# A change to a kernel

A Trainium2 kernel in raw Bass. Each change is traced through the code before it is run; then its result is given, and at the end why.

## The inputs

From the reference program:

~~~python
D_MODEL = 1024
BATCH = 1
SEQ = 512
DEPTH = 2
N_MIXERS = 2
RWKV_HEAD_SIZE = 64
RWKV_HEADS = D_MODEL // RWKV_HEAD_SIZE
DECAY_LORA = 64
AAA_LORA = 64
GATE_LORA = 160
GN_EPS = 64e-5
N_SHIFT_BRANCHES = 6
POOL_WINDOWS = (2, 4, 8, 16)
POOL_GROUPS = 4
POOL_GROUP_WIDTH = D_MODEL // POOL_GROUPS
PEER_HEADS = 8
N_KEYS = 128
N_EXPERTS = N_KEYS * N_KEYS
PEER_TOPK = 16
PEER_DK = 256
PEER_DK_HALF = PEER_DK // 2
PEER_BLOCK = 128
ALPHA = (2 * DEPTH) ** 0.25
BETA = (8 * DEPTH) ** -0.25
LN_EPS = 1e-5
N_MOD = 6
kernel_name = 'hybrid_rwkv7_pool_peer_deepnorm_adaln'
_drawn_inputs = setup_inputs
def setup_inputs(seed: int = 0) -> dict:
    key = jax.random.key(seed)
    ks = list(jax.random.split(key, 32))
    D = D_MODEL
    n_rwkv = (DEPTH + 1) // 2
    n_pool = DEPTH // 2
    H, N = RWKV_HEADS, RWKV_HEAD_SIZE
    return {
        'x': _normal(ks[0], (BATCH, SEQ, D), 1.0),
        'c': _normal(ks[1], (BATCH, D), 1.0),
        'ada_w': _normal(ks[2], (DEPTH, D, N_MOD * D), D ** -0.5),
        'ada_b': _normal(ks[3], (DEPTH, N_MOD * D), 0.02),
        'ln_g': 1.0 + _normal(ks[4], (DEPTH, 2, D), 0.05),
        'ln_b': _normal(ks[5], (DEPTH, 2, D), 0.02),
        'rw_mu': jax.random.uniform(ks[6], (n_rwkv, N_SHIFT_BRANCHES, D), jnp.float32),
        'rw_w_rkv': _normal(ks[7], (n_rwkv, 3, D, D), D ** -0.5),
        'rw_w0': jax.random.uniform(ks[8], (n_rwkv, D), jnp.float32, -6.0, -1.0),
        'rw_w1': _normal(ks[9], (n_rwkv, D, DECAY_LORA), 0.5 * D ** -0.5),
        'rw_w2': _normal(ks[10], (n_rwkv, DECAY_LORA, D), 0.5 * DECAY_LORA ** -0.5),
        'rw_a0': _normal(ks[11], (n_rwkv, D), 0.1),
        'rw_a1': _normal(ks[12], (n_rwkv, D, AAA_LORA), D ** -0.5),
        'rw_a2': _normal(ks[13], (n_rwkv, AAA_LORA, D), AAA_LORA ** -0.5),
        'rw_g1': _normal(ks[14], (n_rwkv, D, GATE_LORA), D ** -0.5),
        'rw_g2': _normal(ks[15], (n_rwkv, GATE_LORA, D), GATE_LORA ** -0.5),
        'rw_k_k': 0.85 + _normal(ks[16], (n_rwkv, D), 0.05),
        'rw_k_a': 1.0 + _normal(ks[17], (n_rwkv, D), 0.05),
        'rw_r_k': _normal(ks[18], (n_rwkv, H, N), 0.1),
        'rw_lnx_g': 1.0 + _normal(ks[19], (n_rwkv, D), 0.05),
        'rw_lnx_b': _normal(ks[20], (n_rwkv, D), 0.02),
        'rw_w_o': _normal(ks[21], (n_rwkv, D, D), BETA * D ** -0.5),
        'pl_w_in': _normal(ks[22], (n_pool, D, D), D ** -0.5),
        'pl_w_grp': _normal(ks[23], (n_pool, POOL_GROUPS, POOL_GROUP_WIDTH, POOL_GROUP_WIDTH), POOL_GROUP_WIDTH ** -0.5),
        'pl_scale': 1.0 + _normal(ks[24], (n_pool, D), 0.1),
        'pl_w_out': _normal(ks[25], (n_pool, D, D), BETA * D ** -0.5),
        'pe_w_q': _normal(ks[26], (DEPTH, D, PEER_HEADS * PEER_DK), D ** -0.5),
        'pe_keys': _normal(ks[27], (DEPTH, PEER_HEADS, 2, N_KEYS, PEER_DK_HALF), PEER_DK_HALF ** -0.5),
        'pe_u': _normal(ks[28], (DEPTH, N_EXPERTS, D), D ** -0.5),
        'pe_v': _normal(ks[29], (DEPTH, N_EXPERTS, D), BETA),
    }
def setup_inputs(seed=0):
    import zlib
    import numpy as np
    out = dict(_drawn_inputs(seed))
    spreads = {}
    factors = {'rw_w1': 2.95, 'rw_w2': 3.056, 'rw_a0': 3.197, 'rw_lnx_g': 3.126, 'rw_lnx_b': 4.54}
    for name, (base, spread) in spreads.items():
        noise = np.random.default_rng([zlib.crc32(name.encode()), seed]).standard_normal(out[name].shape)
        drawn = base * np.exp(spread * noise) if base else spread * noise
        out[name] = __import__('jax').numpy.asarray(drawn.astype(out[name].dtype))
    for name, factor in factors.items():
        out[name] = (out[name] * factor).astype(out[name].dtype)
    return out
~~~

## The kernel

This version passes the check below. Parts that the changes do not touch are left out, as marked.

~~~python
from contextlib import ExitStack
import concourse.bass as bass
from concourse import mybir
F32 = mybir.dt.float32
F32R = mybir.dt.float32r
U32 = mybir.dt.uint32
ALU = mybir.AluOpType
ACT = mybir.ActivationFunctionType
AX = mybir.AxisListType
P = 128
HEAD = 64
TOPK = 16
POOL_WINDOWS = (2, 4, 8, 16)
DEPTH = 2
# ... lines 15 to 17 left out
N_MOD = 6
# ... lines 19 to 21 left out
    def __init__(self, eng, sem, per=0):
        self.eng, self.sem, self.per, self.base, self.n, self.turn = eng, sem, per, 0, 0, None
# ... lines 24 to 41 left out
def signals(nc, ctx, prefix, made, last):
    def sem(name):
        made.append(nc.alloc_semaphore(prefix + name))
        return made[-1]
# ... lines 46 to 48 left out
    if last:
        ctx.callback(end)
    return sem
class Arena:
    def __init__(self, nc, prefix, offset, end):
        self.nc, self.prefix, self.offset, self.end = nc, prefix, offset, end
    def __call__(self, name, shape, dtype=F32):
# ... lines 56 to 60 left out
        assert self.offset <= self.end, f"{self.prefix}_{name} ends at {self.offset} of {self.end}"
# ... lines 62 to 64 left out
FIRST_MODS = 2
BESIDE_PRODUCTS = DEPTH * N_MOD - FIRST_MODS
# ... lines 67 to 69 left out
HALF_P = P // 2
def scan_views(held):
    at, views = 0, {}
    for name, n in (("masks", 4 * P), ("sums", 2 * P), ("eye", HALF_P), ("pairs", HALF_P), ("levels", SCAN_LEVELS * HALF_P),
                    ("spread", 8 * P)):
        views[name] = held[:, at:at + n]
        at += n
    return views
def turn_x(pe, const, x_sb, banks, x_loaded, x_turned, h_made):
    TT, KT = x_sb.shape[1], x_sb.shape[2] // P
    for k in range(KT):
        if k >= 2:
            pe.wait_ge(h_made, k - 1)
        for t in range(TT):
            if k == 0 and x_loaded is not None:
                pe.wait_ge(x_loaded[t], 16)
            mm = pe.transpose(banks[k % 2][:, t * P:(t + 1) * P], x_sb[:, t, k * P:(k + 1) * P], const["ident"][:])
        mm.then_inc(x_turned, 1)
def modulate(nc, dve, const, layer, which, banks, hT, at, x_turned, h_made):
    KT, S = hT.shape[1], 512
    for k in range(KT):
        dve.wait_ge(x_turned, k + 1)
        col = (layer * N_MOD + which) * KT + k
        shift, scale = const["modT"][:, col:col + 1], const["modT"][:, col + KT:col + KT + 1]
        nc.vector.tensor_scalar(hT[:, k, at:at + S], banks[k % 2][:, 0:S], scale, shift, ALU.mult,
                                ALU.add).then_inc(h_made, 1)
def phase_rwkv_products(nc, made, const, arena, rw, xT, p, cols_in, const_in, heads_in, scan_in, ada, mod_rows):
    with ExitStack() as ctx:
        sem = signals(nc, ctx, "rwp_", made, False)
        KT, S = xT.shape[1], xT.shape[2]
        D = KT * P
        TT = S // P
        HALF = D // 2
        DL, AL, GL = p["w1"].shape[1], p["a1"].shape[1], p["g1"].shape[1]
        GR = GL - P
        NH = D // HEAD
        modT, ones = const["modT"], const["ones"]
        cols = const["cols"]
        cond, biasT, raw = const["cond"], cols[:, AT_BIAS:COLS], const["mod_raw"]
        hT = arena("hT", [P, KT, S + 1])
        xs = arena("xs", [P, 2, KT, S])
        OWN, MORE = KT, TT
        w_own = arena("w", [P, OWN, D])
        w = [w_own[:, n] for n in range(OWN)] + [rw["s"][:, n] for n in range(MORE)]
        tw, ta, tg = arena("tw", [DL + 1, S]), arena("ta", [P, S]), arena("tg", [P, 2, S])
        sq, sig, mu1 = arena("sq", [P, 2, S]), arena("sig", [P, KT]), arena("mu1", [P, 48])
        mod_acc, to_sum, bias1 = arena("mod_acc", [P, D]), arena("to_sum", [P, KT, NH]), arena("bias1", [P, 2 * KT])
        held = rw["held"]
        w1 = held[:, 0:KT * DL].rearrange("p (k e) -> p k e", e=DL)
        a1 = held[:, KT * DL:KT * (DL + AL)].rearrange("p (k e) -> p k e", e=AL)
        g1 = held[:, KT * (DL + AL):KT * (DL + AL + GL)].rearrange("p (k e) -> p k e", e=GL)
        NF = 4
        first_w = [rw[n][:].rearrange("p k s -> p (k s)")[:, 2 * D * b:2 * D * b + 2 * D].rearrange("p (m k q) -> p m k q", m=2, q=P)
                   for n in ("kT", "aT") for b in range(2)]
        first_acc = [sq[:, b, 0:2 * P].rearrange("p (m q) -> p m q", q=P) for b in range(2)]
# ... lines 125 to 133 stand in the diff
        first_sums = [b[:, 0:2 * KT].rearrange("p (m k) -> p m k", k=KT) for b in (mod_bank, norm_bank)]
        cols_loaded, const_loaded, held_loaded = sem("cols_loaded"), sem("const_loaded"), sem("held_loaded")
        x_loaded = [sem(f"x{k}_loaded") for k in range(KT)]
        sig_made, cond_made, mu1_made = sem("sig"), sem("cond"), sem("mu1")
        first_loaded = [sem(f"first{n}_loaded") for n in range(NF)]
        first_step, first_summed = sem("first_step"), sem("first_summed")
# ... lines 140 to 145 stand in the diff
        part_made, xs_made, product_done, evacuated = sem("part_made"), sem("xs_made"), sem("product_done"), sem("evacuated")
        ta_padded = sem("ta_padded")
        sq_made, norm_step, norm_max, norm_root = sem("sq"), sem("norm_step"), sem("norm_max"), sem("norm_root")
        R0, K0, V0 = 0, KT, 2 * KT
        TW = V0 + RING
        V6 = TW + 1
        S0 = V6 + KT - RING
        TG = S0 + 2 * TT
        GA = TG + 2
        TA = GA + TT
        GB = TA + 1
        A0 = GB + TT
        END = A0 + KT
        xs_order = (0, 1, 2, 3, 5, 4)
        slot_of = {0: 0, 1: 1, 2: 0, 3: 1, 5: 1, 4: 0}
        free_after = {2: K0, 3: V0, 5: TW + 1, 4: S0}
        mods_after = {1: 2, 2: 4, 3: 3, 4: 1}
        assert sum(mods_after.values()) == BESIDE_PRODUCTS
# ... lines 164 to 167 left out
        def w_at(n, k):
            at = KT * n + k
            return at % (OWN + MORE), 16 * (at // (OWN + MORE) + 1)
        block = ctx.enter_context(nc.Block())
        @block.sync
        def _(sp):
            def load_first(k):
                if k >= NF:
                    sp.wait_ge(first_step, KT * (k - NF + 1))
                for m in range(2):
                    sp.dma_start(first_w[k % NF][:, m].rearrange("p k q -> p (k q)"), ada[m, k]).then_inc(first_loaded[k % NF], 16)
# ... lines 179 to 184 stand in the diff
            for k in range(KT):
                if k + 1 < KT:
                    load_first(k + 1)
                sp.dma_start(hT[:, k, 1:S + 1], xT[:, k]).then_inc(x_loaded[k], 16)
                load_w(0, k)
# ... lines 190 to 192 left out
            for t, name in ((w1, "w1"), (a1, "a1"), (g1, "g1")):
                sp.dma_start(t, p[name].rearrange("(k p) e -> p k e", p=P)).then_inc(lora_loaded, 16)
            sp.wait_ge(product_done, K0)
            for k in range(MORE, KT):
                load_w(1, k)
            for k in range(KT - MORE):
                load_w(2, k)
            sp.wait_ge(product_done, V0)
            for k in range(KT - MORE, KT):
# ... lines 202 to 209 stand in the diff
            sp.dma_start(mod_rows.rearrange("(m p) -> m p", p=P), raw_rows).then_inc(rows_stored, 16)
            sp.wait_ge(held_loaded, 16)
            sp.wait_ge(rows_stored, 16)
            sp.wait_ge(const_loaded, 32)
        @block.gpsimd
        def _(pool):
            nc.gpsimd.memset(ta[AL:P, :], 0.0).then_inc(ta_padded, 1)
            pool.wait_ge(first_step, KT * 6)
            for n in range(BESIDE_PRODUCTS * KT):
                ahead, slot = NM if n < NV else NG, mod_at(n)[0]
                if n >= ahead:
                    pool.wait_ge(mod_used, n - ahead + 1)
                pool.dma_start(mod_w[slot], ada[FIRST_MODS + n // KT, n % KT]).then_inc(mod_loaded[slot], 16)
        @block.vector
        def _(dve):
            v = nc.vector
            ch = Chain(dve, sem("dve"))
            v.memset(tw[DL:DL + 1, :], 1.0).then_inc(row_made, 1)
# ... lines 228 to 260 left out
            def shift_part(i, n, k):
                dve.wait_ge(h_made, k + 1)
                v.tensor_scalar(xs[:, slot_of[n], k], hT[:, k, 0:S], cols[:, n * KT + k:n * KT + k + 1], None,
                                ALU.mult).then_inc(part_made, 1)
            def own_part(i, n, k):
                dve.wait_ge(part_made, i * KT + k + 1)
                v.scalar_tensor_tensor(out=xs[:, slot_of[n], k], in0=hT[:, k, 1:S + 1], scalar=mu1[:, n * KT + k:n * KT + k + 1],
                                       in1=xs[:, slot_of[n], k], op0=ALU.mult, op1=ALU.add).then_inc(xs_made, 1)
            def add_mod(n):
                k, acc = n % KT, mod_sum[n // KT % 2]
                slot, loaded = mod_at(n)
                dve.wait_ge(mod_loaded[slot], loaded)
                if k == 0:
                    if n >= 2 * KT:
                        dve.wait_ge(mod_summed, n // KT - 1)
                    v.tensor_scalar(acc, mod_w[slot], cond[:, 0:1], None, ALU.mult).then_inc(mod_used, 1)
                else:
                    dve.wait_ge(mod_used, n)
                    v.scalar_tensor_tensor(out=acc, in0=mod_w[slot], scalar=cond[:, k:k + 1], in1=acc, op0=ALU.mult,
                                           op1=ALU.add).then_inc(mod_used, 1)
# ... lines 281 to 289 left out
            for i, n in enumerate(xs_order):
                if n in free_after:
                    dve.wait_ge(product_done, free_after[n])
# ... lines 293 to 298 left out
                if n == 3:
                    n16 = rw["n16"]
                    dve.wait_ge(norm_step, KT)
                    v.tensor_scalar(n16[:], norm_bank[0:NH, :], 1e-24, None, ALU.max).then_inc(norm_max, 1)
                for _ in range(mods_after.get(n, 0) * KT):
                    add_mod(mods)
# ... lines 305 to 311 stand in the diff
            dve.wait_ge(raw_made, 1)
            ch(v.tensor_copy(modT[:, two:], raw[:, two:]))
            for layer in range(DEPTH):
                for n in (1, 4):
                    m = layer * N_MOD + n
                    if m >= FIRST_MODS:
                        of_m = modT[:, m * KT:(m + 1) * KT]
                        ch(v.tensor_scalar(of_m, of_m, 1.0, None, ALU.add))
            dve.wait_ge(raw_turned, 1)
            v.tensor_copy(raw_rows, mod_bank[0:modT.shape[1], 0:P]).then_inc(rows_made, 1)
# ... lines 322 to 334 stand in the diff
                if k >= 2:
                    pe.wait_ge(raw_taken, k - 1)
                for m in range(2):
                    mm = pe.matmul(first_sums[k % 2][:, m, k:k + 1], first_acc[k % 2][:, m], ones[:, 0:1], start=True, stop=True)
                mm.then_inc(first_summed, 1)
            def room(n):
                if n >= RING:
                    pe.wait_ge(evacuated, n - RING + 1)
                return ring[n % RING]
            def product(width, terms):
                n = count[0]
                out = room(n)[0:width, :]
                for j, (lhsT, rhs) in enumerate(terms):
                    mm = pe.matmul(out, lhsT, rhs, start=(j == 0), stop=(j == len(terms) - 1))
                mm.then_inc(product_done, 1)
                count[0] += 1
            def term(n, k, m):
                at, _ = w_at(n, k)
                x = xs[:, slot_of[n], k]
                if n < 2:
                    return w[at][:, m * P:(m + 1) * P], x
                half, t = divmod(m, TT)
                return x[:, t * P:(t + 1) * P], w[at][:, half * HALF:(half + 1) * HALF]
            def step(n, k):
                at, loaded = w_at(n, k)
                pe.wait_ge(w_loaded[at], loaded)
                pe.wait_ge(xs_made, KT * n + k + 1)
                for m in range(RING):
                    out = room(KT * n + m) if k == 0 else ring[(KT * n + m) % RING]
                    mm = pe.matmul(out, *term(n, k, m), start=(k == 0), stop=(k == KT - 1), skip_group_check=True)
                    if k == KT - 1:
                        mm.then_inc(product_done, 1)
                        count[0] += 1
            def rest(n, m):
                product(P, [term(n, k, m) for k in range(KT)])
# ... lines 370 to 382 left out
            for k in range(KT):
                if (1, k) in sums_in:
                    sum_mod(sums_in[1, k])
# ... lines 386 to 392 left out
            sum_mod(2)
# ... lines 394 to 396 left out
            for k in range(KT):
                if (2, k) in sums_in:
                    sum_mod(sums_in[2, k])
# ... lines 400 to 402 left out
                    sum_squares(7)
            pe.wait_ge(lora_loaded, 48)
            pe.wait_ge(xs_made, 4 * KT)
            product(DL, [(w1[:, k], xs[:, slot_of[3], k]) for k in range(KT)])
            sum_mod(7)
# ... lines 408 to 414 stand in the diff
                for t in range(TT):
                    product(P, [(tw[:, t * P:(t + 1) * P], w2[:, half * HALF:(half + 1) * HALF])])
# ... lines 417 to 442 stand in the diff
                product(P, [(a2[:, m * P:(m + 1) * P], ta[:])])
            assert count[0] == END
        @block.scalar
        def _(act):
            def take(n, out, func, width=P, bias=0.0):
                act.wait_ge(product_done, n + 1)
                nc.scalar.activation(out, ring[n % RING][0:width, :], func, bias=bias).then_inc(evacuated, 1)
            def take_v(j):
# ... lines 451 to 456 stand in the diff
            act.wait_ge(cols_loaded, 16)
# ... lines 458 to 474 stand in the diff
            nc.scalar.activation(rw["n16"][:], rw["n16"][:], ACT.Sqrt).then_inc(norm_root, 1)
            for half in range(2):
# ... lines 477 to 488 stand in the diff
    return cols.unsqueeze(2).to_broadcast([P, cols.shape[1], n])
def phase_rwkv_scan(nc, made, const, arena, rw, p, D, S, w_o, w_out):
    with ExitStack() as ctx:
        sem = signals(nc, ctx, "scan_", made, True)
        KT, TT = D // P, S // P
        NH = D // HEAD
# ... lines 495 to 502 left out
        cols, ident = const["cols"], const["ident"]
        c_kk, c_ka, c_rk = cols[:, 64:72], cols[:, 72:80], cols[:, 80:88]
        held = scan_views(rw["held"])
        masks, pairs = held["masks"], held["pairs"]
        levels = held["levels"].rearrange("p (n q) -> p n q", q=H)
        n16, to_heads = rw["n16"], held["spread"][0:NH].rearrange("h (m q) -> h m q", q=P)
        half_of = [slice(0, H), slice(H, P)]
        other = [slice(H, P), slice(0, H)]
# ... lines 511 to 553 left out
        def where(K):
            return K % 2, K // 2, slice(RT * (K % 2), RT * (K % 2) + RT)
        def heads(t):
            return t.rearrange("p (h n) -> p h n", n=HEAD)
        def chunk(name, K):
            r, c, mine = where(K)
            return rw[name][:, mine, c * P:(c + 1) * P]
        def finish_y(eng, ch, K):
            r, c, mine = where(K)
            rd = slice(RD * r, RD * r + RD)
            ch(eng.tensor_tensor(heads(tb[:]), heads(rw["v"][:, c, rd]), spread(bonus[:, K % 3], HEAD), ALU.mult))
# ... lines 565 to 568 left out
            eng.tensor_tensor(rw["g"][:, c, rd], rw["g"][:, c, rd], yc[:], ALU.mult).then_inc(y_finished, 1)
# ... lines 570 to 579 left out
        def _(pool):
            g = nc.gpsimd
            ch = Chain(pool, sem("pool"))
            def prepare_keys(K):
# ... lines 584 to 586 left out
                for m in range(RT):
                    n = RT * r + m
                    ins = g.tensor_scalar(t0[:, m], rw["kT"][:, n, c * P:(c + 1) * P], c_kk[:, n:n + 1], None, ALU.mult)
# ... lines 590 to 594 left out
                    ins = g.tensor_scalar(factor[:, m], rw["aT"][:, n, c * P:(c + 1) * P], c_ka[:, n:n + 1], omka[:, n:n + 1],
                                          ALU.mult, ALU.add)
# ... lines 597 to 638 left out
                ch(v.tensor_tensor(t1[:], t0[:], chunk("aT", K), ALU.mult))
# ... lines 640 to 726 left out
        def _(act):
# ... lines 728 to 741 left out
            def take_d(K, n, s):
                act.wait_ge(d_done, STREAMS * (LV + 1) * K + STREAMS * n + (s + 1))
                mine = slice(SH * s, SH * s + SH)
                if n < LV:
                    a.activation(tt[:, :, mine], tB[s], ACT.Copy).then_inc(d_taken, 1)
# ... lines 747 to 749 left out
                a.activation(inv[H:P, mine, 0:H], tB[s][H:P, 1], ACT.Copy).then_inc(last_taken, 1)
            def round_wo(k):
                act.wait_ge(wo_loaded[k], 16)
                a.activation(w_o["hi"][:, k], w_o["raw"][:, k], ACT.Copy).then_inc(wo_rounded, 1)
# ... lines 754 to 756 left out
            def take_u(K):
                act.wait_ge(u_done, K + 1)
                a.activation(us[:], uB, ACT.Copy).then_inc(u_taken, 1)
            def take_nat(K, b):
                act.wait_ge(nat_done, 2 * K + (b + 1))
                a.activation(nat[:, b].rearrange("p m q -> p (m q)"), natB, ACT.Copy).then_inc(nat_taken, 1)
            def round(K, coming, past):
# ... lines 764 to 782 left out
                a.activation(qs[:], qB, ACT.Copy).then_inc(q_taken, 1)
                for s in range(STREAMS):
                    act.wait_ge(z6_done, STREAMS * K + (s + 1))
                    a.activation(zs[0:H, SH * s:SH * s + SH], zb[s][0:H], ACT.Copy).then_inc(z6_taken, 1)
                for s in range(STREAMS):
                    act.wait_ge(x_done, STREAMS * K + (s + 1))
                    a.activation(inv[H:P, SH * s:SH * s + SH, H:P], zb[s][H:P], ACT.Copy).then_inc(x_taken, 1)
# ... lines 790 to 801 left out
        def _(pe):
# ... lines 803 to 817 left out
            def sum_bonus(K):
# ... lines 819 to 822 left out
                for m in range(RT):
                    for h in range(2):
                        part = half_of[h]
                        mm = pe.matmul(bonB[part, 2 * m:2 * m + 2], rkp[:, m, part], rk_sum[:, RT * r + m], start=True, stop=True,
                                       skip_group_check=True)
# ... lines 828 to 836 left out
            def begin(K, s):
                pe.wait_ge(m4_made, RH * K + SH * (s + 1))
                for b in range(2):
                    pe.matmul(XY[s][:, b, 0:SH * H], identR[:], eyeR[:].rearrange("p i q -> p (i q)"), start=True, stop=False,
                              skip_group_check=True)
                pe.wait_ge(pm_made, STREAMS * K + (s + 1))
                for i in range(SH):
# ... lines 844 to 847 left out
                    for h in range(2):
                        part = half_of[h]
                        mm = pe.matmul(tB[s][other[h], 1, i], ident[part, part], pm[part, j], start=False, stop=True,
                                       skip_group_check=True)
                mm.then_inc(d_done, 1)
            def level(K, n):
                before = STREAMS * LV * K + STREAMS * n
                for s in range(STREAMS):
                    pe.wait_ge(d_taken, before + (s + 1))
                    for i in range(SH):
                        j = SH * s + i
                        for h in range(2):
                            part = half_of[h]
                            mm = pe.matmul(zb[s][other[h], i], m4[part, K % 2, j, part], tt[part, 0, j], start=True, stop=True,
                                           skip_group_check=True)
                    mm.then_inc(z_done, 1)
                for s in range(STREAMS):
                    pe.wait_ge(zs_made, before + (s + 1))
                    for i in range(SH):
                        j = SH * s + i
                        for h in range(2):
                            pe.matmul(tB[s][half_of[h], 0, i], tt[other[h], 1, j], zs[other[h], j], start=False, stop=True,
                                      skip_group_check=True)
                        for h in range(2):
                            mm = pe.matmul(tB[s][other[h], 1, i], zs[other[h], j], tt[other[h], 1, j], start=False, stop=True,
                                           skip_group_check=True)
                    mm.then_inc(d_done, 1)
            def join_lower(K):
                for s in range(STREAMS):
                    pe.wait_ge(last_taken, STREAMS * K + (s + 1))
                    for i in range(SH):
                        j = SH * s + i
                        mm = pe.matmul(zb[s][0:H, i], m4[0:H, K % 2, j, H:P], tt[0:H, 0, j], start=True, stop=True,
                                       skip_group_check=True)
# ... lines 882 to 889 left out
            def make_q(K):
# ... lines 891 to 894 left out
                for q in range(RT):
                    m = RT * r + q
                    for h in range(2):
                        pe.matmul(qB[other[h], q * P:(q + 1) * P], AR[:, m, 0, half_of[h]], state[:, m], start=True, stop=False,
                                  skip_group_check=True)
# ... lines 900 to 922 left out
            def make_y(K):
# ... lines 924 to 926 left out
                for q in range(RT):
                    m = RT * r + q
                    for h in range(2):
                        pe.matmul(yB[half_of[h], q * P:(q + 1) * P], AR[:, m, 1, half_of[h]], state[:, m], start=True, stop=False,
                                  skip_group_check=True)
                    for i in range(2):
                        j, lo = 2 * q + i, (2 * m + i) * HEAD
                        mine = slice(j * HEAD, (j + 1) * HEAD)
                        for h in range(2):
                            pe.matmul(yB[half_of[h], mine], m4[:, b, j, P + H * h:P + H * h + H], us[:, mine], start=False, stop=False,
                                      skip_group_check=True)
# ... lines 938 to 1008 left out
def load_norm_rows(sp, kept, layer, which, mod_rows, ln_g, ln_b, loaded):
    D = ln_g.shape[0]
# ... lines 1011 to 1019 left out
    v, D = nc.vector, nt["square"].shape[1]
# ... lines 1021 to 1027 left out
    a, D = nc.scalar, nt["square"].shape[1]
# ... lines 1029 to 1043 left out
def phase_mixer_out(nc, made, const, arena, kept, y_rows, w, x, load_norm):
    with ExitStack() as ctx:
        sem = signals(nc, ctx, "out0_", made, False)
        xt, gate, g_row, b_row = kept["x"], kept["gate"], kept["g_row"], kept["b_row"]
        TT, D = xt.shape[1], xt.shape[2]
        KT, S = D // P, TT * P
        nt = norm_tiles(arena, sem, D, TT)
        yhi, ylo = arena("yhi", [P, KT, S], F32R), arena("ylo", [P, KT, S], F32R)
        ps = ctx.enter_context(nc.psum_tensor("out0_ps", [P, 6, 512], F32))
# ... lines 1053 to 1066 left out
        def _(pe):
# ... lines 1068 to 1073 left out
            def add(t, k):
                ts = slice(t * P, (t + 1) * P)
                for half in range(2):
                    ds = slice(half * 512, (half + 1) * 512)
                    for n, (a, b) in enumerate(((yhi[:, k, ts], w["hi"][:, k, ds]), (yhi[:, k, ts], w["lo"][:, k, ds]),
                                                (ylo[:, k, ts], w["hi"][:, k, ds]))):
                        mm = pe.matmul(yb[t % 2][:, half], a, b, start=(k == 0 and n == 0), stop=(k == KT - 1 and n == 2),
                                       skip_group_check=True)
# ... lines 1082 to 1099 left out
        def _(act):
            for k in range(KT):
                act.wait_ge(turned, k + 1)
                nc.scalar.activation(yhi[:, k], tb[k % 2], ACT.Copy).then_inc(yhi_made, 1)
# ... lines 1104 to 1118 left out
def phase_pool_mixer(nc, made, const, arena, base, kept, w_in, load_norm, p):
    with ExitStack() as ctx:
        sem = signals(nc, ctx, "pool_", made, False)
        xt, gate, g_row, b_row = kept["x"], kept["gate"], kept["g_row"], kept["b_row"]
        TT, D = xt.shape[1], xt.shape[2]
        KT, S = D // P, TT * P
        GROUPS = len(POOL_WINDOWS)
# ... lines 1126 to 1141 left out
        ps = ctx.enter_context(nc.psum_tensor("pool_ps", [P, 8, 512], F32))
        ring, xb, cb = [ps[:, b] for b in range(KT)], [ps[:, 4], ps[:, 5]], ps[:, 6]
# ... lines 1144 to 1149 left out
        product_done, z_made, p_made = sem("product"), sem("z_made"), sem("p_made")
# ... lines 1151 to 1170 left out
        def _(pe):
# ... lines 1172 to 1177 left out
            def add_z(m, k):
                ms = slice(m * P, (m + 1) * P)
                for n, (a, b) in enumerate(((w_in["hi"][:, k, ms], hi[:, k]), (w_in["lo"][:, k, ms], hi[:, k]),
                                            (w_in["hi"][:, k, ms], lo[:, k]))):
                    mm = pe.matmul(ring[m], a, b, start=(k == 0 and n == 0), stop=(k == KT - 1 and n == 2),
                                   skip_group_check=True)
# ... lines 1184 to 1186 left out
            for k in range(KT):
# ... lines 1188 to 1190 left out
                for m in range(FIRST):
                    mm = add_z(m, k)
                    if k == KT - 1:
                        mm.then_inc(product_done, 1)
# ... lines 1195 to 1197 left out
            pe.transpose(cb[:, 0:KT], scale_rows[:], const["ident"][0:KT, 0:KT]).then_inc(scale_turned, 1)
            pe.wait_ge(scale_made, 1)
            for k in range(KT):
                for m in range(FIRST, KT):
                    mm = add_z(m, k)
                    if k == KT - 1:
                        mm.then_inc(product_done, 1)
# ... lines 1205 to 1207 left out
            for m in range(KT):
# ... lines 1209 to 1214 left out
                mm.then_inc(product_done, 1)
            for t in range(TT):
# ... lines 1217 to 1219 left out
                for k in range(KT):
# ... lines 1221 to 1225 left out
                    for half in range(2):
                        ds = slice(half * 512, (half + 1) * 512)
                        for n, (a, b) in enumerate(((hi[:, k, ts], whi[:, k, ds]), (hi[:, k, ts], wlo[:, k, ds]),
                                                    (lo[:, k, ts], whi[:, k, ds]))):
                            mm = pe.matmul(yb[t % 2][:, half], a, b, start=(k == 0 and n == 0), stop=(k == KT - 1 and n == 2),
                                           skip_group_check=True)
                mm.then_inc(y_done, 1)
        @block.scalar
        def _(act):
            a = nc.scalar
            for k in range(KT):
                act.wait_ge(h_made, k + 1)
                a.activation(hi[:, k], hT[:, k], ACT.Copy).then_inc(hi_made, 1)
            def take_z(m):
                act.wait_ge(product_done, m + 1)
                a.activation(zT[:, m, PAD:], ring[m], ACT.Copy).then_inc(z_made, 1)
            for m in range(FIRST):
                take_z(m)
            for k in range(KT - 1):
                act.wait_ge(w_loaded[k], 16)
                act.wait_ge(w_used, k + 1)
                a.activation(whi[:, k], w[:, k], ACT.Copy).then_inc(whi_made, 1)
# ... lines 1248 to 1250 left out
            a.activation(whi[:, KT - 1], w[:, KT - 1], ACT.Copy).then_inc(whi_made, 1)
            act.wait_ge(scale_made, 1)
            for m in range(KT):
                act.wait_ge(product_done, KT + m + 1)
                a.activation(hi[:, m], ring[m], ACT.Copy, scale=scale[:, m:m + 1]).then_inc(yhi_made, 1)
# ... lines 1256 to 1258 left out
        def _(dve):
# ... lines 1260 to 1289 left out
            for g, win in enumerate(POOL_WINDOWS):
# ... lines 1291 to 1300 left out
                src, dst, other, reach = zT[:, two], s_a, s_b, 1
                while reach < win:
                    ch(v.tensor_tensor(dst[:, :, PAD:], src[:, :, PAD:], src[:, :, PAD - reach:PAD + S - reach], ALU.add))
                    src, dst, other, reach = dst[:], other, dst, 2 * reach
# ... lines 1305 to 1321 left out
BLOCK_TILES = 16
NU, NH, NL = 6, 3, 4
# ... lines 1324 to 1332 left out
def phase_peer(nc, made, const, arena, kept, pe_t, name, layer, w_q, keysT, uT, u_rows, v_tab, v_rows, mod_rows, w_dram, gelu_dram,
               load_norm, dst, w_next=None):
    with ExitStack() as ctx:
        sem = signals(nc, ctx, name + "_", made, True)
        x_sb = kept["x"]
        TT, D = x_sb.shape[1], x_sb.shape[2]
        KT, S = D // P, TT * P
# ... lines 1340 to 1345 left out
        GROUPS = P // G
# ... lines 1347 to 1351 left out
        HALF, HALF_TILES, PIECES = GROUPS // 2, BLOCK_TILES // 2, 4
# ... lines 1353 to 1445 left out
        with nc.Block() as block:
            @block.sync
            def _(sp):
# ... lines 1449 to 1460 left out
                def store_piece(hh, n):
                    t, half = divmod(hh, 2)
                    rows_ = slice(n * (P // PIECES), (n + 1) * (P // PIECES))
                    sp.dma_start(w_dram[t, half, :, rows_].rearrange("j i t -> j (i t)"),
                                 wb[:, half, rows_].rearrange("p i t -> p (i t)")).then_inc(w_stored[half], 16)
# ... lines 1466 to 1480 left out
                for n in range(2):
                    at = (layer * N_MOD + 3 + n) * D
                    sp.dma_start(h_rows[n][:], mod_rows[at:at + D].partition_broadcast(P)).then_inc(h_rows_loaded, 16)
                for e in range(ET):
# ... lines 1485 to 1490 left out
                    if 1 <= hh <= 2 * DT and r < PIECES:
                        if r == 0:
                            sp.wait_ge(taken, HALF * hh)
                        store_piece(hh - 1, r)
                    if e == ET - NU:
                        for half in range(2):
                            sp.wait_ge(w_stored[half], 16 * PIECES * DT)
# ... lines 1498 to 1516 left out
                if dst is not None:
                    for i, t in enumerate((GT, 0, 1, 2)):
                        sp.wait_ge(nt["normed"], i + 1)
                        sp.dma_start(rows(dst)[:, t], x_sb[:, t]).then_inc(stored, 16)
                    sp.wait_ge(stored, 16 * TT)
            @block.tensor
            def _(pe):
                turn_x(pe, const, x_sb, ub, None, x_turned, h_made)
                pe.wait_ge(h_made, KT)
                def query(n):
# ... lines 1527 to 1529 left out
                    for s in range(2):
                        cs = slice(s * P, (s + 1) * P)
# ... lines 1532 to 1618 left out
            def _(act):
                a = nc.scalar
                def tile_step(e):
# ... lines 1622 to 1626 left out
                    if n < ET:
                        act.wait_ge(u_loaded[n % NU], 16 * (n // NU) + 16)
                        a.activation(uhi[:, n % NH], u[:, n % NU], ACT.Copy).then_inc(uhi_made, 1)
                def take_query(n):
                    for s in range(2):
                        act.wait_ge(q_done, 2 * n + (s + 1))
                        a.activation(qT[:, n % 2, s], qb[s], ACT.Copy).then_inc(q_taken, 1)
                def take_scores(n):
                    for s in range(2):
# ... lines 1636 to 1638 left out
                        a.activation(sc[:, s], sb[s], ACT.Copy).then_inc(s_taken, 1)
                def round_query(n, half):
# ... lines 1641 to 1646 left out
                    a.activation(whi[:, n % 2, ks].rearrange("p k e -> p (k e)"), wq[:, n % 2, ks].rearrange("p k e -> p (k e)"),
                                 ACT.Copy).then_inc(whi_made, 1)
                def take_group(n):
# ... lines 1650 to 1653 left out
                    a.activation(wb[:, hh % 2, :, q * G:(q + 1) * G], hb[n % 2].rearrange("p t i -> p i t"), ACT.Copy).then_inc(taken, 1)
                def take_v(q, turns, e):
# ... lines 1656 to 1658 left out
                    a.activation(vhi[:, q % NH], vr[:, q % NU], ACT.Copy).then_inc(vhi_made, 1)
                def take_p(q, e):
# ... lines 1661 to 1663 left out
                    a.activation(phi[:, q % NH], pf[q % NH], ACT.Copy).then_inc(phi_made, 1)
                def round_next(k):
                    if w_next is not None:
                        act.wait_ge(next_loaded[k], 16)
                        a.activation(next_hi[:, k], next_raw[:, k], ACT.Copy).then_inc(next_rounded, 1)
# ... lines 1669 to 1906 left out
def hybrid_trunk(nc, x, xT, ada, ln_g, ln_b, cols_in, const_in, heads_in, scan_in, rw_w_rkv, rw_w0, rw_w1, rw_w2, rw_a1, rw_a2,
# ... lines 1908 to 1910 left out
    S, D = x.shape
    KT, TT = D // P, S // P
# ... lines 1913 to 1919 left out
    const = dict(made=made, ident=made[:, 0:P], ones=made[:, P:2 * P], iota=made[:, 2 * P:3 * P],
# ... lines 1921 to 1927 left out
    rw = {n: rwa(n, [P, KT, S]) for n in ("rT", "kT", "aT")}
    rw.update({n: rwa(n, [P, TT, D]) for n in ("s", "v", "g")})
    rw.update(n16=rwa("n16", [D // HEAD, S]), held=rwa("held", [P, 2304]))
    pr = dict(w0=rw_w0[0], w_rkv=rw_w_rkv[0], w1=rw_w1[0], w2=rw_w2[0], a1=rw_a1[0],
              a2=rw_a2[0], g1=rw_g1[0], g2=rw_g2[0], lnx_g=rw_lnx_g[0], lnx_b=rw_lnx_b[0])
# ... lines 1933 to 1944 left out
    def peer(layer, dst, w_next=None):
# ... lines 1946 to 1955 left out
def constants(np):
    p, q = np.arange(P)[:, None], np.arange(P)[None, :]
    half, j = p % HALF_P, np.arange(HALF_P)[None, :]
# ... lines 1959 to 1970 left out
def laid_out(np, inputs):
# ... lines 1972 to 1982 left out
    L, D, _ = w_q.shape
# ... lines 1984 to 2004 left out
~~~

## The check

Each version is built for the chip and then run in the instruction-level simulator with its race detector on. The run must end, and the outputs must be finite and agree with the reference within bounds. A version can fail by a data race, a semaphore race, a deadlock, NaN or inf, wrong values, a read of memory that it has not written, or a refusal by the build. The simulator fills memory that was never written with NaN and refuses most reads of bytes that still belong to an earlier tile.

## Change 1, to the kernel above

~~~diff
--- before.py
+++ after.py
@@ -125,9 +125,14 @@
         NG, NV = TT, 5 * KT
         mod_w = [rw[n][:, t] for n in ("g", "v") for t in range(NG)]
         NM = len(mod_w)
-        mod_sum = [mod_acc[:], rw["aT"][:].rearrange("p k s -> p (k s)")[:, 0:D]]
+        beside = rw["aT"][:].rearrange("p k s -> p (k s)")
+        mod_sum = [mod_acc[:], beside[:, 0:D]]
+        QUARTER = D // 4
+        mod_out = [beside[:, D + QUARTER * b:D + QUARTER * (b + 1)] for b in range(2)]
+        mod_row = beside[0:BESIDE_PRODUCTS * KT, D + 2 * QUARTER:D + 2 * QUARTER + P]
         raw_rows = sq[0:modT.shape[1], 0, 0:P]
-        w2, a2, g2a, g2b = w[0][0:DL + 1, :], w[1], w[2], w[3][0:GR, :]
+        w2, a2, g2a, g2b = w[0][0:DL + 1, :], w[1], w[2], w[3]
+        quarter = [slice(GR * q, GR * (q + 1)) for q in range(P // GR)]
         RING = 6
         ps = ctx.enter_context(nc.psum_tensor("rwp_ps", [P, 8, 512], F32))
         ring, mod_bank, norm_bank = [ps[:, b] for b in range(RING)], ps[:, 6], ps[:, 7]
@@ -140,6 +145,7 @@
         raw_taken, shifts_made = sem("raw_taken"), sem("shifts")
         mod_loaded = [sem(f"mod{n}_loaded") for n in range(NM)]
         mod_used, mod_summed, raw_made = sem("mod_used"), sem("mod_summed"), sem("raw_made")
+        mod_taken, mod_gathered, mod_turned = sem("mod_taken"), [sem(f"mod_gathered{b}") for b in range(2)], sem("mod_turned")
         raw_turned, rows_made, rows_stored = sem("raw_turned"), sem("rows_made"), sem("rows_stored")
         h_made, pad_made, row_made = sem("h_made"), sem("pad_made"), sem("row_made")
         w_loaded, lora_loaded, low_loaded = [sem(f"w{n}_loaded") for n in range(OWN + MORE)], sem("lora_loaded"), sem("low_loaded")
@@ -179,6 +185,13 @@
             def load_w(n, k):
                 slot, _ = w_at(n, k)
                 sp.dma_start(w[slot], p["w_rkv"][n][k * P:(k + 1) * P, :]).then_inc(w_loaded[slot], 16)
+            def gather_mod(n):
+                sp.wait_ge(mod_taken, n + 1)
+                if n >= 2:
+                    sp.wait_ge(mod_gathered[n % 2], 32 * (n // 2))
+                for c in range(2):
+                    sp.dma_start(mod_row[n * KT + c:n * KT + c + KT - 1:2],
+                                 mod_out[n % 2][0:P:GR, c * P:(c + 1) * P]).then_inc(mod_gathered[n % 2], 16)
             sp.dma_start(cols[:], cols_in).then_inc(cols_loaded, 16)
             load_first(0)
             sp.dma_start(const["made"][:], const_in).then_inc(const_loaded, 16)
@@ -202,8 +215,10 @@
                 load_w(2, k)
             sp.dma_start(w2[0:DL], p["w2"]).then_inc(low_loaded, 16)
             sp.dma_start(w2[DL:DL + 1], p["w0"].rearrange("(a d) -> a d", a=1)).then_inc(low_loaded, 16)
-            for dst, s in ((a2[0:AL, :], p["a2"]), (g2a, p["g2"][0:P, :]), (g2b, p["g2"][P:GL, :])):
+            for dst, s in ((a2[0:AL, :], p["a2"]), (g2a, p["g2"][0:P, :]), *((g2b[q], p["g2"][P:GL, :]) for q in quarter)):
                 sp.dma_start(dst, s).then_inc(low_loaded, 16)
+            for n in range(BESIDE_PRODUCTS):
+                gather_mod(n)
             sp.wait_ge(product_done, TA + 1)
             sp.dma_start(held[:, 0:scan_in.shape[1]], scan_in).then_inc(held_loaded, 16)
             sp.wait_ge(rows_made, 1)
@@ -305,7 +320,7 @@
                     mods += 1
             dve.wait_ge(norm_root, 1)
             ch(v.reciprocal(n16[:], n16[:]))
-            dve.wait_ge(mod_summed, BESIDE_PRODUCTS)
+            dve.wait_ge(mod_turned, 1)
             two = FIRST_MODS * KT
             ch(v.tensor_copy(raw[:, two:], mod_bank[:, 0:BESIDE_PRODUCTS * KT]))
             v.tensor_tensor(raw[:], raw[:], biasT, ALU.add).then_inc(raw_made, 1)
@@ -322,13 +337,13 @@
         @block.tensor
         def _(pe):
             count = [0]
-            def sum_column(n, k):
-                return pe.matmul(mod_bank[:, n * KT + k:n * KT + k + 1], mod_sum[n % 2][:, k * P:(k + 1) * P], ones[:, 0:1],
-                                 start=True, stop=True)
             def sum_mod(n):
                 pe.wait_ge(mod_used, KT * (n + 1))
-                for k in range(KT):
-                    mm = sum_column(n, k)
+                if n >= 1:
+                    pe.wait_ge(mod_taken, n)
+                for q in range(4):
+                    mm = pe.matmul(mod_bank[quarter[q], QUARTER * (n % 2):QUARTER * (n % 2 + 1)], ones[:, 0:GR],
+                                   mod_sum[n % 2][:, QUARTER * q:QUARTER * (q + 1)], start=True, stop=True, skip_group_check=True)
                 mm.then_inc(mod_summed, 1)
             def sum_first(k):
                 pe.wait_ge(first_step, KT * (k + 1))
@@ -408,7 +423,7 @@
             rest(2, 6)
             rest(2, 7)
             assert count[0] == S0
-            pe.wait_ge(low_loaded, 16 * 5)
+            pe.wait_ge(low_loaded, 16 * 8)
             pe.wait_ge(row_made, 1)
             pe.wait_ge(evacuated, TW + 1)
             for half in range(2):
@@ -417,26 +432,36 @@
             pe.wait_ge(xs_made, 5 * KT)
             product(P, [(g1[:, k, 0:P], xs[:, slot_of[5], k]) for k in range(KT)])
             sum_mod(8)
-            product(GR, [(g1[:, k, P:GL], xs[:, slot_of[5], k]) for k in range(KT)])
+            out = room(TG + 1)
+            for k in range(KT):
+                for q in quarter:
+                    mm = pe.matmul(out[q], g1[:, k, P:GL], xs[:, slot_of[5], k], start=(k == 0), stop=(k == KT - 1),
+                                   skip_group_check=True)
+            mm.then_inc(product_done, 1)
+            count[0] += 1
             def gates(half):
+                cs, at = slice(half * HALF, (half + 1) * HALF), (GA, GB)[half]
                 for t in range(TT):
-                    cs = slice(half * HALF, (half + 1) * HALF)
-                    product(P, [(tg[:, 0, t * P:(t + 1) * P], g2a[:, cs]), (tg[0:GR, 1, t * P:(t + 1) * P], g2b[:, cs])])
+                    pe.matmul(room(at + t), tg[:, 0, t * P:(t + 1) * P], g2a[:, cs], start=True, stop=False, skip_group_check=True)
+                for t in range(TT):
+                    pe.matmul(ring[(at + t) % RING], tg[quarter[t], 1, t * P:(t + 1) * P], g2b[quarter[t], cs], start=False, stop=True,
+                              skip_group_check=True).then_inc(product_done, 1)
+                count[0] += TT
             pe.wait_ge(evacuated, TG + 2)
             gates(0)
             pe.wait_ge(xs_made, 6 * KT)
-            pe.wait_ge(mod_used, KT * 10)
-            for k in range(KT):
-                mm = pe.matmul(room(TA)[0:AL, :] if k == 0 else ring[TA % RING][0:AL, :], a1[:, k], xs[:, slot_of[4], k],
-                               start=(k == 0), stop=(k == KT - 1), skip_group_check=True)
-                last = sum_column(9, k)
-            mm.then_inc(product_done, 1)
-            count[0] += 1
-            last.then_inc(mod_summed, 1)
+            sum_mod(9)
+            product(AL, [(a1[:, k], xs[:, slot_of[4], k]) for k in range(KT)])
             gates(1)
             pe.wait_ge(evacuated, TA + 1)
             pe.wait_ge(ta_padded, 1)
             for m in range(KT):
+                if m == 0:
+                    for b in range(2):
+                        pe.wait_ge(mod_gathered[b], 16 * BESIDE_PRODUCTS)
+                    rows_in = BESIDE_PRODUCTS * KT
+                    pe.wait_ge(mod_taken, BESIDE_PRODUCTS)
+                    pe.transpose(mod_bank[:, 0:rows_in], mod_row, const["ident"][0:rows_in, 0:rows_in]).then_inc(mod_turned, 1)
                 if m == KT // 2:
                     pe.wait_ge(raw_made, 1)
                     pe.transpose(mod_bank[0:modT.shape[1], 0:P], raw[:], const["ident"][:]).then_inc(raw_turned, 1)
@@ -451,6 +476,12 @@
                 half, t = divmod(j, TT)
                 n = V0 + j if j < RING else V6 + j - RING
                 take(n, rw["v"][:, t, half * HALF:(half + 1) * HALF], ACT.Copy)
+            def take_mod(n):
+                act.wait_ge(mod_summed, n + 1)
+                if n >= 2:
+                    act.wait_ge(mod_gathered[n % 2], 32 * (n // 2))
+                nc.scalar.activation(mod_out[n % 2], mod_bank[:, QUARTER * (n % 2):QUARTER * (n % 2 + 1)],
+                                     ACT.Copy).then_inc(mod_taken, 1)
             def take_gates(half):
                 for t in range(TT):
                     take((GA, GB)[half] + t, rw["g"][:, t, half * HALF:(half + 1) * HALF], ACT.Copy)
@@ -458,17 +489,25 @@
             nc.scalar.activation(sig[:], cols[:, AT_COND:AT_BIAS], ACT.Sigmoid).then_inc(sig_made, 1)
             for m in range(KT):
                 take(R0 + m, rw["rT"][:, m], ACT.Copy)
+            take_mod(0)
+            take_mod(1)
             for m in range(KT):
+                if m == KT - 1:
+                    take_mod(2)
                 act.wait_ge(product_done, K0 + m + 1)
                 if m >= 2:
                     act.wait_ge(norm_step, m - 1)
                 nc.scalar.activation(sq[:, m % 2], ring[(K0 + m) % RING], ACT.Square,
                                      scale=cols[:, 64 + m:65 + m]).then_inc(sq_made, 1)
                 take(K0 + m, rw["kT"][:, m], ACT.Copy)
+            take_mod(3)
             act.wait_ge(mod_used, NV)
+            for n in range(4, 7):
+                take_mod(n)
             for j in range(RING):
                 take_v(j)
             take(TW, tw[0:DL], ACT.Tanh, DL)
+            take_mod(7)
             for j in range(RING, KT):
                 take_v(j)
             act.wait_ge(norm_max, 1)
@@ -477,12 +516,14 @@
                 for t in range(TT):
                     take(S0 + half * TT + t, rw["s"][:, t, half * HALF:(half + 1) * HALF], ACT.Sigmoid)
             take(TG, tg[:, 0], ACT.Sigmoid)
-            take(TG + 1, tg[0:GR, 1], ACT.Sigmoid, GR)
+            take_mod(8)
+            take(TG + 1, tg[:, 1], ACT.Sigmoid)
+            take_mod(9)
             act.wait_ge(mod_used, BESIDE_PRODUCTS * KT)
             take_gates(0)
             take(TA, ta[0:AL], ACT.Copy, AL)
             take_gates(1)
-            act.wait_ge(mod_summed, BESIDE_PRODUCTS)
+            act.wait_ge(mod_turned, 1)
             for m in range(KT):
                 take(A0 + m, rw["aT"][:, m], ACT.Sigmoid, bias=cols[:, 56 + m:57 + m])
 def spread(cols, n):
~~~

### Trace

1. The diff in order.
   - Views: `mod_out[0..1]` take columns 1024:1280 and 1280:1536 of flattened `aT`. `mod_row` takes rows 0:80, columns 1536:1664. `g2b` becomes all of `w[3]`, and `quarter` is four 32-partition slices.
   - Semaphores: `mod_taken`, `mod_gathered[0..1]` and `mod_turned` are new.
   - SP: `gather_mod` is new, `g2b` gets four loads, and ten gathers precede the `held` load.
   - DVE: the wait before the `mod_bank` copy becomes `mod_turned`.
   - PE: `sum_mod` is rewritten, `low_loaded` becomes 16*8, the TG+1 product and `gates` are split over quadrants, `sum_mod(9)` stands before the AL product, and `mod_row` is transposed.
   - ACT: ten `take_mod` calls, a full-height `tg[:, 1]`, and a `mod_turned` wait before the A0 takes.

2. Numbers: KT=8, TT=4, GR=32, QUARTER=256, BESIDE_PRODUCTS=10, RING=6. R0=0, K0=8, V0=16, TW=22, V6=23, S0=25, TG=33, GA=35, TA=39, GB=40, A0=44, END=52.

3. Is the new sum the right number? `ones[:, 0:GR]` has K=128 and M=32, and the moving operand is 256 columns. Output partitions 32q..32q+31 all hold the column sums of quarter q, in columns 256*(n%2). Each output stays in one bank and starts at 0, 32, 64 or 96. `start=True` clears bits only, as the Trainium skill's PSUM page says, and nothing accumulates here. All 128×256 cells are written before ACT copies them.

4. Does the gather place them correctly? Quarter q holds k=2q and 2q+1. For c, the source is partitions 0,32,64,96, columns 128c:128c+128. The destination `n*8+c : n*8+c+7 : 2` gives four rows, k=c, c+2, c+4, c+6. For n=9, c=1 these are 73,75,77,79, inside 80. Partition steps are in dim 0 on both sides. The transpose with an 80×80 identity gives `mod_bank[p, n*8+k]`, the layout that DVE copies. Values and shapes match.

5. Semaphore values. Each gather adds 32 to its parity. `take_mod(2)` waits for 32, which is gather 0 complete; `take_mod(9)` waits for 128 on parity 1, which is gathers 1,3,5,7. Could a later gather fill an earlier wait? Gather n waits `mod_taken >= n+1`, and SP also waits for the previous gather of that parity, so no. PE waits 16*10=160 on each parity, exactly five gathers. `mod_taken` ends at 10 and `mod_turned` at 1.

6. Bank 6 access. `sum_mod(n)` waits `mod_taken >= n`, so PE never writes while ACT reads n-1; `take_mod(n)` waits `mod_summed >= n+1`. The transpose waits `mod_taken >= 10`, DVE waits for it, and the later `raw` transpose waits `raw_made`. The bank conflict suspicion is closed by these waits. `first_sums` earlier used the same bank; DVE's `mod_used` comes after those reads, though part of that code is left out.

7. Memory in `aT`. `first_w[2]` and `[3]` covered it. PE waited for `first_step` up to 64 in `sum_first` before any `sum_mod`, and ACT is behind PE through `mod_summed`. SP follows ACT. `mod_sum[1]` ends at column 1024, where `mod_out[0]` begins. The final sigmoids overwrite `aT` after `mod_turned`, which follows every gather and PE's read of `mod_row`. `act.wait_ge(mod_used, 80)` stays, so DVE is finished there too.

8. Can the order ACT, SP, PE lock early? ACT takes R0..R7 and then `take_mod(0)`, `take_mod(1)`. Six step products of n=1 need evacuated 8+5-6+1=8, already met, so sums 0 and 1 can run among the steps. The `sums_in` table itself is left out, but its (1, k) entries precede the explicit `sum_mod(2)`. PE product 15 needs only evacuated 10.

9. `take_mod(2)` stands before m=7, with 15 evacuated. It needs gather 0, and SP reaches that after `product_done >= 16` and loads. Product 15 needs none of the blocked ACT work. `step(2, 0)` needs up to evacuated 21-6+1=16, supplied by `take(K0 + 7)` after `take_mod(2)`. `take_mod(3)` then needs `sum_mod(3)` and gather 1; neither needs a V take.

10. `take_mod(4..6)` precede all V takes. Within the `(2, k)` loop `room` is asked only at k=0, so sums placed in that loop can finish with no V evacuation. Product TW needs evacuated 17, after the loop. DVE's mod 6 needs `norm_step` 8, from `sum_squares(7)` on PE; the old `sum_mod` already needed that order through `mod_used`. The hidden `sums_in` positions cannot be checked further. `take_mod(7)` follows `take(TW)`, matching `sum_mod(7)` directly after that product.

11. Late part. PE does product 33, then `sum_mod(8)`, then TG+1; ACT does `take(TG)`, `take_mod(8)`, then `take(TG + 1)`. Product 34 needs evacuated 29, reached by the S0 takes. Is `take_mod(9)` before `take_gates(0)` a lock? `gates(0)` needs evacuated 35 and rooms up to 33, both met. PE then waits `xs_made` 48 and runs `sum_mod(9)`, so ACT proceeds. AL product 39 needs 34. `gates(1)` at 43 needs 38, and `take_gates(0)` brings it. No cycle appears.

12. The quadrant products. TG+1 writes four disjoint quadrants of one bank, each with its own `start` at k=0, and the Trainium skill's PSUM page makes the zero region bank × quadrant. Its last matmul alone increments, and the tensor engine page states that matmuls complete in order. `take(TG + 1)` then fills all of `tg[:, 1]`.

13. `gates`: both operands of each K=32 product start at partition 32t, with a full 128-row output. Does this breach the rule on different row tiles in one bank? The four row tiles go to four different ring banks, 35..38 mod 6 = 5,0,1,2. Each bank's starting K=128 product was issued earlier. The `g2[128:160]` copy exists in every quadrant: loads are 2+1+1+4=8, matching 16*8. `w[3]` was last read by n=1, k=7, before V0. Count adds 4 per call, so END still holds at 52.

14. `held` is loaded only after all gathers and TA+1; its PE readers are finished, and no gather needs it. Semaphore growth is four; the total cannot be formed.

15. Forecast: no fault follows from the printed lines. The riskiest access is the gather of `mod_out` against its reuse by ACT, closed by `act.wait_ge(mod_gathered[n % 2], 32 * (n // 2))`. The remaining doubt lies in the unseen `sums_in` order.

Verdict before the run: it passes the check (chance of passing: 82 in 100).

### Result

The version passed the check. It also gave the right result on a Trainium2 chip.

## Why change 1 passed

A near version failed with a data race:

~~~text
PsumBankConflict: PSUM bank conflict (core 0): PE WRITE(rwp_ps) and the earlier Activation READ(rwp_ps) both use PSUM bank 6, partitions 0-31, and nothing orders them: the earlier instruction is Activation instruction #10 and engine PE is only synchronized with Activation instructions through #9.
Prior Instruction I-1522 : ACT Activation wait:S[rwp_mod_summed]>=1 out=[dt.float32@rw_aT_56_set+1024:[[4096, 128], [1, 256]]] in=[dt.float32@rwp_ps_set+3072:[[4096, 128], [1, 256]], 0, 1, 0] func=ActivationFunctionType.Copy  update:S[rwp_mod_taken]++1
[cut]
~~~

From that version to this one:

~~~diff
--- before.py
+++ after.py
@@ -340,6 +340,6 @@
             def sum_mod(n):
                 pe.wait_ge(mod_used, KT * (n + 1))
-                if n >= 2:
-                    pe.wait_ge(mod_taken, n - 1)
+                if n >= 1:
+                    pe.wait_ge(mod_taken, n)
                 for q in range(4):
                     mm = pe.matmul(mod_bank[quarter[q], QUARTER * (n % 2):QUARTER * (n % 2 + 1)], ones[:, 0:GR],
@@ -461,4 +461,5 @@
                         pe.wait_ge(mod_gathered[b], 16 * BESIDE_PRODUCTS)
                     rows_in = BESIDE_PRODUCTS * KT
+                    pe.wait_ge(mod_taken, BESIDE_PRODUCTS)
                     pe.transpose(mod_bank[:, 0:rows_in], mod_row, const["ident"][0:rows_in, 0:rows_in]).then_inc(mod_turned, 1)
                 if m == KT // 2:
@@ -500,6 +501,7 @@
                                      scale=cols[:, 64 + m:65 + m]).then_inc(sq_made, 1)
                 take(K0 + m, rw["kT"][:, m], ACT.Copy)
+            take_mod(3)
             act.wait_ge(mod_used, NV)
-            for n in range(3, 7):
+            for n in range(4, 7):
                 take_mod(n)
             for j in range(RING):
~~~

The place most likely to break is PSUM bank 6. `sum_mod(n)` writes columns 0:256 or 256:512 of `mod_bank` by parity, and both halves lie in one 2 KiB bank. Disjoint halves do not separate PE from Activation. The Trainium skill's PSUM page says that two engines collide per bank and quadrant, whatever the columns, and the message applies the same rule.

The line that keeps it right is `pe.wait_ge(mod_taken, n)` under `if n >= 1`: PE writes sum n only when ACT has read sum n-1. `act.wait_ge(mod_summed, n + 1)` orders the other direction.

The near version waited `mod_taken` for n-1, from n=2 on, as if the halves were two banks. The message names Activation instruction #10, a read at offset 3072 = 6*512 that waits for `rwp_mod_summed` 1. The sigmoid and eight `rT` takes make nine instructions, so #10 is `take_mod(0)`, and PE was synchronized only through #9. The PE write is likely the first matmul of `sum_mod(1)`, on partitions 0-31, since that sum then had no `mod_taken` wait.

The last read, `take_mod(9)`, meets the transpose into the same bank. `pe.wait_ge(mod_taken, BESIDE_PRODUCTS)` states that order directly. The transpose already waited for gathers that follow `mod_taken`; a version lacking only this line was not run.

The trace in hindsight. The forecast was right. Step 6 decided it: "PE never writes while ACT reads n-1" is exactly what the near version lost. The counts hold on recount: 32 per gather, 160 per parity, `low_loaded` 16*8, and the room waits of 8, 10, 16, 17, 29, 33, 34 and 38. Steps 8 and 10 rested on the left-out `sums_in` positions, and step 6 partly on left-out lines about `first_sums`. The simulator pass settles the doubt about a lock there, and the chip run gave the right result with the 32-row `gates` products of step 13. Step 15 named the reuse of `mod_out` as riskiest, while the near run failed on the bank that step 6 closed.

To carry over. When a result is double-buffered in column halves of one PSUM bank, check that the writer waits for the reader of the immediately preceding result, because two engines conflict by bank and quadrant, not by column.
